# A change to a kernel

A Trainium2 kernel in raw Bass. Each change is traced through the code before it is run; then its result is given, and at the end why.

## The inputs

From the reference program:

~~~python
D_MODEL = 1024
BATCH = 1
SEQ = 1024
DEPTH = 1
GRID_W = 64
HEAD_DIM = 64
D_MIX = D_MODEL
A_HEADS = 8
A_KV_HEADS = 2
B_HEADS = 8
A_WIDTH = A_HEADS * HEAD_DIM
A_KV_WIDTH = A_KV_HEADS * HEAD_DIM
B_WIDTH = B_HEADS * HEAD_DIM
SPLITS = (A_WIDTH, A_KV_WIDTH, A_KV_WIDTH, A_WIDTH, B_WIDTH, B_WIDTH, B_WIDTH, B_WIDTH)
D_IN = sum(SPLITS)
Q_BLOCK = 128
AXIS_DIM = HEAD_DIM // 2
ROPE_PAIRS = AXIS_DIM // 2
ROPE_THETA = 10000.0
NA_KH = 8
NA_KW = 16
NA_COL_BLOCK = 16
NA_BAND = NA_COL_BLOCK + NA_KW
EPS = 1e-6
A_HEAD_DIM = 64
A_WIDTH_2 = A_HEADS * A_HEAD_DIM
DECAY_LORA = 64
ICLR_LORA = 64
DECAY_SCALE = 0.6065306597
GN_EPS = 64e-5
QK_NOPE_DIM = 64
QK_ROPE_DIM = 32
V_HEAD_DIM = 64
Q_LORA_RANK = 256
KV_LORA_RANK = 128
B_WIDTH_2 = B_HEADS * V_HEAD_DIM
NORM_EPS = 1e-6
N_BRANCHES = 2
SHIFT_COLS = 3 * A_WIDTH_2 + DECAY_LORA + ICLR_LORA
IN_COLS = SHIFT_COLS + A_WIDTH_2 + Q_LORA_RANK + KV_LORA_RANK + QK_ROPE_DIM + B_WIDTH_2 + N_BRANCHES * D_MODEL
def setup_inputs(seed=0):
    out = dict(first_inputs(seed))
    for name, value in second_inputs(seed + 1).items():
        if name != "x":
            out[name + "_2"] = value
    return out
def setup_inputs(seed=0):
    import zlib
    import numpy as np
    out = dict(_drawn_inputs(seed))
    spreads = {}
    factors = {'norm_gain': 8.0,
     'q_norm_a': 8.0,
     'k_norm_a': 8.0,
     'na_rpb': 8.0,
     'b_gate_2': 8.0,
     'k_k_2': 49.144,
     'gn_bias_2': 58.593,
     'g_q_2': 8.0,
     'g_kv_2': 7.947,
     'w0_2': 3.376,
     'w_decay_up_2': 6.012,
     'w_iclr_up_2': 2.888,
     'k_a_2': 8.0,
     'gn_gain_2': 8.0}
    for name, (base, spread) in spreads.items():
        noise = np.random.default_rng([zlib.crc32(name.encode()), seed]).standard_normal(out[name].shape)
        drawn = base * np.exp(spread * noise) if base else spread * noise
        out[name] = __import__('jax').numpy.asarray(drawn.astype(out[name].dtype))
    for name, factor in factors.items():
        out[name] = (out[name] * factor).astype(out[name].dtype)
    return out
~~~

## The kernel

This version passes the check below. Parts that the changes do not touch are left out, as marked.

~~~python
from contextlib import ExitStack
import numpy as np
import concourse.bass as bass
from concourse import mybir
F = mybir.dt.float32
R = mybir.dt.float32r
I32 = mybir.dt.int32
ALU = mybir.AluOpType
ACT = mybir.ActivationFunctionType
X = mybir.AxisListType.X
KB = 1024
T = 1024
D = 1024
NT = 8
# ... lines 15 to 19 left out
C_COS, C_SIN, C_RST = 978, 978 + 512, 978 + 1024
# ... lines 21 to 65 left out
    def __init__(self, sem, engine=None, step=1):
        self.sem, self.engine, self.step, self.n, self.at = sem, engine, step, 0, {}
    def up(self, key):
        self.n += self.step
        self.mark(key)
        if self.engine is not None:
            self.engine.last = (self.sem, self.n)
        return self.step
# ... lines 74 to 82 left out
    def end(self, phase):
        self.at[phase] = self.last
# ... lines 85 to 95 left out
    def wait_ge(self, sem, value):
        if Event.tables_known and value and self.seen.get(id(sem), 0) < value:
            self.seen[id(sem)] = value
            self.engine.wait_ge(sem, value)
# ... lines 100 to 103 left out
def tile128(i):
    return slice(128 * i, 128 * i + 128)
def half512(half):
    return slice(512 * half, 512 * half + 512)
def build(nc, a, out):
    ctx = ExitStack()
    with ctx:
        EVENTS = []
        def event(name, engine=None, step=1):
            EVENTS.append(Event(ctx.enter_context(nc.semaphore(name)), engine, step))
            return EVENTS[-1]
        def landing(name):
            return event("d_" + name, None, 16)
        BASE = nc.sbuf_base + (-nc.sbuf_base) % 32
        count = [0]
        def sb(shape, dt, offset):
            count[0] += 1
            return nc.alloc_sbuf_tensor_at(f"t{count[0]}", shape, dt, offset=BASE + offset)
        PE, ACTE, DVE, POOL = Engine(), Engine(), Engine(), Engine()
        EVERY = (PE, ACTE, DVE, POOL)
        ps_all = ctx.enter_context(nc.psum_tensor("ps", [128, 4096], F))
        banks = [ps_all[:, 512 * i:512 * (i + 1)] for i in range(8)]
        ALL = tuple(range(8))
        HIGH = tuple(range(6))
        where = {}
        def psum(key):
            return banks[where.get(key, 0)]
        RA, RW, RC, RS, W0 = 0, 64 * KB, 104 * KB, 108 * KB, 114 * KB
        AH = sb([128, 8, T], R, RA)
        AL = sb([128, 8, T], R, RA + 32 * KB)
        WST = sb([128, 2048], F, RW)
        WHI = [sb([128, 2048], R, RW + (8 + 8 * i) * KB) for i in range(2)]
        WLO = [sb([128, 2048], R, RW + (24 + 8 * i) * KB) for i in range(2)]
# ... lines 137 to 143 left out
        RSM = sb([128, 16], F, RS + 4160)
        RIN = sb([128, 16], F, RS + 4224)
        GST = sb([128, 256], F, RS + 4928)
# ... lines 147 to 149 left out
        MIXA = sb([128, 8, 512], F, W0)
# ... lines 151 to 165 left out
        MIXB = sb([128, 8, 512], F, W0 + 16 * KB)
        QH = sb([128, 2, T], R, W0 + 32 * KB)
        QL = sb([128, 2, T], R, W0 + 40 * KB)
        KH = sb([128, 2, T], R, W0 + 48 * KB)
        KL = sb([128, 2, T], R, W0 + 56 * KB)
        VB = sb([128, 8, 256], F, W0 + 64 * KB)
        BI = sb([128, 4, 14, 64], F, W0 + 72 * KB)
        SBN = [sb([128, 640], F, W0 + 86 * KB + 2560 * i) for i in range(3)]
        XN = sb([128, 8, D], F, W0)
        XR = sb([128, 8, D], F, W0 + 32 * KB)
# ... lines 176 to 182 stand in the diff
        RST = sb([128, 512], F, W0 + 18 * KB)
        KA1 = sb([128, 4], F, W0 + 20 * KB)
# ... lines 185 to 210 left out
        slots = [Slot(n) for n in range(2)]
# ... lines 212 to 244 left out
            return t_.rearrange("p (c t) -> p c t", t=64)
        def dram(name, shape):
# ... lines 247 to 253 stand in the diff
        cn_d = dram("compressed_spill", [T, 416])
        zb_d = dram("zb_spill", [4, 128, T])
        y_d = dram("recurrence_spill", [4, 128, T])
        xv = a["x"].rearrange("a (i p) c -> i p (a c)", p=128)
        wplan = []
        w1 = a["w_in"].rearrange("a k n -> (a k) n")
        w2 = a["w_in_2"]
        wo1 = a["w_out"].rearrange("a k n -> (a k) n")
# ... lines 262 to 274 left out
        for pair in PAIRS:
# ... lines 276 to 283 left out
        for c in range(0, 1024, 256):
            wplan.append(([a["w_o_2"][:, c:c + 256]], 8, 256))
        def wsize(b):
# ... lines 287 to 299 stand in the diff
        d_y = [landing(f"y{n}") for n in range(2)]
        d_ga = [landing(f"ga{n}") for n in range(2)]
        d_ya = [landing(f"ya{n}") for n in range(4)]
        def by(engine, *those):
            return [event(n, engine) for n in those]
        dense_mm, tile_tr, vec_tr, head_tr, score_mm, prob_tr, value_mm, out_mm = by(
            PE, "dense_mm", "tile_tr", "vec_tr", "head_tr", "score_mm", "prob_tr", "value_mm", "out_mm")
        prep_mm, turn_tr, gram_mm, inv_mm, plan_mm, chain_mm, norm_mm, lat_tr = by(
            PE, "prep_mm", "turn_tr", "gram_mm", "inv_mm", "plan_mm", "chain_mm", "norm_mm", "lat_tr")
        w_hi, square, tile_hi, qkv_out, rope_sq, gate_a, split_hi, head_q, prob, prob_hi, value_hi, value_t = by(
            ACTE, "w_hi", "square", "tile_hi", "qkv_out", "rope_sq", "gate_a", "split_hi", "head_q", "prob", "prob_hi", "value_hi", "value_t")
        qk_hi, v_out, g_out, g_silu, dense_out, prep_a, inv_a, plan_a, norm_a, lat_a, merge_a = by(
            ACTE, "qk_hi", "v_out", "g_out", "g_silu", "dense_out", "prep_a", "inv_a", "plan_a", "norm_a", "lat_a", "merge_a")
        w_lo_v, norm_v, tile_lo, rope_v, gain_v, split_lo, head_k, top, prob_lo, attn_v, pos_v, vec_v, value_lo = by(
            DVE, "w_lo_v", "norm_v", "tile_lo", "rope_v", "gain_v", "split_lo", "head_k", "top", "prob_lo", "attn_v", "pos_v", "vec_v", "value_lo")
        qk_lo, mixed_v, resid_v, prep_v, gram_v, inv_v, plan_v, chain_v, norm2_v, lat_v, merge_v = by(
            DVE, "qk_lo", "mixed_v", "resid_v", "prep_v", "gram_v", "inv_v", "plan_v", "chain_v", "norm2_v", "lat_v", "merge_v")
        half_p, w_lo, power_p, rope_p, zero_p, bias_p, prep_p, lat_p = by(
            POOL, "half_p", "w_lo", "power_p", "rope_p", "zero_p", "bias_p", "prep_p", "lat_p")
        class Weights:
# ... lines 320 to 322 left out
            def fetch_next(self):
                n = self.ready + (self.coming is not None)
                if n < len(wplan) and self.coming is None:
                    if self.fetch:
                        self.fetch(n)
                    self.coming = [n, 0]
# ... lines 329 to 340 left out
            def enter(self):
                self.b += 1
                if self.ready <= self.b:
                    self.fetch_next()
                    self.split(True)
                self.fetch_next()
# ... lines 347 to 358 stand in the diff
        A_ITEMS = [(kv, h, i) for kv in range(2) for i in range(NT) for h in range(4)]
        B_ITEMS = {(hh, inner): [(hh, h, i, inner) for h in range(4) for i in ((2, 3, 4, 5) if inner else (0, 1, 6, 7))]
                   for hh in range(2) for inner in range(2)}
# ... lines 362 to 457 left out
        def pe_program(e, w):
            held = [[] for _ in range(8)]
            rot = [0]
            def bank_at(key, b, *emptied):
                for ev, k in held[b]:
                    w.wait_ge(*ev[k])
                held[b] = list(emptied)
                where[key] = b
                return banks[b]
            def bank(key, choice, *emptied):
                rot[0] += 1
                return bank_at(key, choice[rot[0] % len(choice)], *emptied)
            wt = Weights(left=lambda b: dense_mm.mark(("block", b)))
            def enter():
                wt.enter()
                b = wt.b
                w.wait_ge(*w_hi[b, wlast(b)])
                w.wait_ge(*w_lo[b, wlast(b) if b else 1])
                if b == 0:
                    w.wait_ge(*w_lo_v[3])
                return wview(WHI, b), wview(WLO, b)
# ... lines 479 to 488 left out
            def by_tokens(dst, i, hi, lo, kt, key, acts=(AH, AL), ready=None):
                product(dst, [(acts[0][:, k, tile128(i)], acts[1][:, k, tile128(i)]) for k in range(kt)],
                        [(hi[:, k, :], lo[:, k, :]) for k in range(kt)], key, ready)
# ... lines 492 to 494 left out
            def turn_tile(phase, i, src):
                for g in range(2):
                    key = (phase, i, g)
                    ps = bank(key, ALL, (tile_hi, key), (tile_lo, key))
                    for k in range(4):
                        m = e.transpose(ps[:, tile128(k)], src[:, 512 * g + 128 * k:512 * g + 128 * k + 128], ident)
                    m.then_inc(tile_tr.sem, tile_tr.up(key))
# ... lines 502 to 646 left out
            for hh in range(2):
                for what in "qk":
                    hi, lo = enter()
# ... lines 650 to 655 left out
                hi, lo = enter()
                for i in range(NT):
                    ps = bank(("v", hh, i), ALL, (v_out, (hh, i)))
                    by_tokens(ps[:, 0:256], i, hi, lo, 8, ("v", hh, i))
                wt.leave()
# ... lines 661 to 667 stand in the diff
                            m = e.matmul(ps, AL[:, k, tile128(i)], hi[:, k, :], start=False, stop=k == 7)
                            if k == 7:
                                m.then_inc(dense_mm.sem, dense_mm.up(("gb", hh, i)))
                            yield
                gate_parts = gate_work()
                def between(n):
                    for _ in range(0 if n % 2 else 4):
                        next(gate_parts, None)
                for inner in range(2):
                    def scores(item, ps, z):
                        _, h, i, inner = item
# ... lines 679 to 690 left out
                    def values(item, k):
                        _, h, i, inner = item
                        w.wait_ge(*v_out[hh, NT - 1])
                        return VB[:, window(i, inner)[1] // 128 + k, 64 * h:64 * h + 64]
                    attention(FIRST_Z["b", hh, inner], B_ITEMS[hh, inner], lambda item: [128] * 4 + ([64] if item[3] else []),
                              scores, values, (SBN, SBN), between, (6, 6))
                for _ in gate_parts:
# ... lines 698 to 705 stand in the diff
                    if g:
                        w.wait_ge(*mixed_v["gated", i])
                    for k in range(4):
# ... lines 709 to 728 stand in the diff
                        yield
                    elif what == "mm":
                        b = wt.b
                        hi, lo = wview(WHI, b), wview(WLO, b)
# ... lines 733 to 738 stand in the diff
                            else:
                                turned("n", 4 * key[3] + 3)
# ... lines 741 to 1028 left out
            for x, (br, n) in enumerate(MERGES):
                hi, lo = enter()
# ... lines 1031 to 1045 left out
            for n in range(4):
                hi, lo = enter()
                for i in range(NT):
# ... lines 1049 to 1052 left out
                    by_tokens(ps[:, 0:256], i, hi, lo, 8, ("wo", n, i), ready=ready)
                wt.leave()
        def act_program(e, w):
# ... lines 1056 to 1071 stand in the diff
            w.wait_ge(*d_x[0]["in"])
            norm_square("x", 0, XS[0][:, :], JUNK[:, :], 0)
# ... lines 1074 to 1134 left out
            def attention(z0, items, width, bufs, between=None):
                pbuf, tbuf = bufs
                n_items = len(items)
                biased = 64 <= z0 < 128
                for n in range(n_items + 2):
                    if n < n_items:
                        z, wd = z0 + n, width(items[n])
                        p = pbuf[z % len(pbuf)][:, 0:wd]
                        w.wait_ge(*top[z])
                        if n >= len(pbuf) and not biased:
                            w.wait_ge(*prob_tr[z - len(pbuf), (width(items[n - len(pbuf)]) - 1) // 512])
                        src = p if biased else ps_all[:, 1024 * (z % 2):1024 * (z % 2) + wd]
                        e.activation(p, src, ACT.Exp, bias=NMX[:, z % 16:z % 16 + 1], scale=1.0, accum_out=RSM[:, z % 16:z % 16 + 1]).then_inc(
                            prob.sem, prob.up(z))
                    if 1 <= n <= n_items and width(items[n - 1]) > 512:
                        z, wd = z0 + n - 1, width(items[n - 1])
                        w.wait_ge(*prob_tr[z, 1])
                        if n - 1 >= len(tbuf) and not biased:
                            w.wait_ge(*value_mm[z - len(tbuf)])
                        rows, cols = (64, 128) if wd == 576 else (128, wd - 512)
                        e.activation(tbuf[z % len(tbuf)][0:rows, 512:512 + cols], psum(("t", z, 1))[0:rows, 0:cols], ACT.Copy).then_inc(
                            prob_hi.sem, prob_hi.up((z, 1)))
                    if between:
                        between(n)
            def paired(P, pbuf, tbuf, otbuf, between=None):
                for n in range(-1, len(P) + 2):
# ... lines 1161 to 1169 left out
                    if n + 1 < len(P):
# ... lines 1171 to 1174 left out
                        e.activation(pbuf[z % 2][:, 0:wd], ps_all[:, 1024 * (z % 2):1024 * (z % 2) + wd], ACT.Exp, bias=NMX[:, z % 16:z % 16 + 1],
                                     scale=1.0, accum_out=RSM[:, z % 16:z % 16 + 1]).then_inc(prob.sem, prob.up(z))
# ... lines 1177 to 1203 left out
            for hh in range(2):
# ... lines 1205 to 1217 left out
                for i in range(NT):
                    wt.tick(12)
                    w.wait_ge(*dense_mm["v", hh, i])
                    e.activation(VB[:, i, :], psum(("v", hh, i))[:, 0:256], ACT.Copy).then_inc(v_out.sem, v_out.up((hh, i)))
                wt.leave()
                wt.enter()
                def gate_work(hh=hh):
# ... lines 1225 to 1236 stand in the diff
                        next(gate_parts, None)
                if hh:
                    for i in range(NT):
                        w.wait_ge(*g_out[0, i])
                        e.activation(MIXB[:, i, 256:512], MIXB[:, i, 256:512], ACT.Silu).then_inc(g_silu.sem, g_silu.up((1, i)))
                for inner in range(2):
                    attention(FIRST_Z["b", hh, inner], B_ITEMS[hh, inner], lambda item: 576 if item[3] else 512, (SBN, SBN), between)
                for _ in gate_parts:
                    pass
                wt.leave()
# ... lines 1247 to 1284 stand in the diff
                        st = STG[stage_of(key)]
                        if key[0] == "c":
# ... lines 1287 to 1290 left out
                        e.activation(o, i, ACT.Copy).then_inc(dense_out.sem, dense_out.up(key))
            def unit(il, u):
# ... lines 1293 to 1395 left out
                yield STAGE_US
                yield NORM_US
# ... lines 1398 to 1403 stand in the diff
                il.fill(3)
            il.units_all()
# ... lines 1406 to 1473 left out
                    e.activation(ZT[:, :], ZT[:, :], ACT.Silu).then_inc(lat_a.sem, lat_a.up(("zt", k)))
# ... lines 1475 to 1513 left out
        def dve_program(e, w):
            wt = Weights()
            def first_weights():
                for p in (0, 2, 3):
                    o = slice(512 * p, 512 * p + 512)
                    w.wait_ge(*w_hi[0, p])
                    e.tensor_tensor(WLO[0][:, o], WST[:, o], WHI[0][:, o].bitcast(F), ALU.subtract).then_inc(w_lo_v.sem, w_lo_v.up(p))
            def mean_square(phase, i, c0):
                w.wait_ge(*square[phase, i])
                e.tensor_scalar(STAT[:, c0 + 8 + i:c0 + 9 + i], STAT[:, c0 + i:c0 + i + 1], 1.0 / D, 1e-6, ALU.mult, ALU.add).then_inc(
                    norm_v.sem, norm_v.up(("ms", phase, i)))
            def normed(phase, i, src, dst, gain, c0, key):
# ... lines 1526 to 1537 stand in the diff
                normed("x", i, XS[i][:, :], XS[i][:, :], GAIN1[:, :], 0, ("x", i))
            def rope_stat(n, j0):
                return STAT[:, j0 + 64 + 32 * n:j0 + 64 + 32 * n + 8 * HEADS[n][1]]
# ... lines 1541 to 1631 left out
            def attention(z0, items, width, bufs, stat, out_of, between=None):
                pbuf, tbuf = bufs
                n_items = len(items)
                biased = 64 <= z0 < 128
                for n in range(n_items + 2):
                    if n < n_items:
                        stat(items[n], z0 + n, n)
                    if 1 <= n <= n_items:
                        z, wd = z0 + n - 1, min(512, width(items[n - 1]))
                        w.wait_ge(*prob_tr[z, 0])
                        if n - 1 >= len(tbuf) and not biased:
                            w.wait_ge(*value_mm[z - len(tbuf)])
                        e.tensor_copy(tbuf[z % len(tbuf)][:, 0:wd], psum(("t", z, 0))[:, 0:wd]).then_inc(prob_lo.sem, prob_lo.up((z, 0)))
                    if n >= 2:
                        z = z0 + n - 2
                        c = slice(z % 16, z % 16 + 1)
                        w.wait_ge(*prob[z])
                        e.reciprocal(RIN[:, c], RSM[:, c]).then_inc(attn_v.sem, attn_v.up((z, "sum")))
                        w.wait_ge(*value_mm[z])
                        w.wait_ge(*attn_v[z, "sum"])
                        o, gate = out_of(items[n - 2])
                        if gate is None:
                            e.tensor_scalar(o, psum(("o", z))[:, 0:64], RIN[:, c], None, ALU.mult).then_inc(attn_v.sem, attn_v.up((z, "out")))
                        else:
                            w.wait_ge(*gate)
                            e.scalar_tensor_tensor(out=o, in0=psum(("o", z))[:, 0:64], scalar=RIN[:, c], in1=o, op0=ALU.mult, op1=ALU.mult).then_inc(
                                attn_v.sem, attn_v.up((z, "out")))
                    if between:
                        between(n)
# ... lines 1661 to 1727 left out
            for hh in range(2):
                for q in EVERY:
                    w.wait_ge(*q[("attention b", 0) if hh else "attention a"])
                for what in "qk":
                    wt.enter()
                    for c in range(2):
                        for half in range(2):
                            key = (what, hh, c, half)
                            hi, lo = ((QH, QL), (KH, KL))["qk".index(what)]
                            w.wait_ge(*qk_hi[key])
                            e.scalar_tensor_tensor(out=lo[:, c, half512(half)], in0=psum(key), scalar=0.125 if what == "q" else 1.0,
                                                   in1=hi[:, c, half512(half)].bitcast(F), op0=ALU.mult, op1=ALU.subtract).then_inc(
                                qk_lo.sem, qk_lo.up(key))
                    wt.leave()
# ... lines 1742 to 1748 stand in the diff
                        _, h, i, inner = item
                        wd, _, j0 = window(i, inner)
                        p = SBN[z % 3][:, 0:wd]
                        w.wait_ge(*score_mm[z])
                        w.wait_ge(*value_mm[z - 3] if n >= 3 else (value_mm[z0 - 1] if z0 > 64 else (None, 0)))
# ... lines 1754 to 1756 left out
                        e.tensor_tensor(p, ps_all[:, 1024 * (z % 2):1024 * (z % 2) + wd], BI[:, h, j0:j0 + wd // 64, :].rearrange("p r c -> p (r c)"),
                                        ALU.add).then_inc(attn_v.sem, attn_v.up((z, "biased")))
                        w.wait_ge(*attn_v[z, "biased"])
                        maximum(p, z)
                    def gated_b(item):
                        _, h, i, _ = item
# ... lines 1763 to 1797 stand in the diff
            tile_rest("n", 7)
            DVE.end("norms")
            for q in EVERY:
                w.wait_ge(*q["norms"])
            for i in range(NT):
                w.wait_ge(*d_x[i]["spill"])
# ... lines 1804 to 1814 left out
            def unit(il, u):
# ... lines 1816 to 1823 left out
                BD = S.BD
# ... lines 1825 to 2004 left out
                e.tensor_tensor(YT[:, :], YT[:, :], ZAT[:, :], ALU.mult).then_inc(*normal("gated"))
# ... lines 2006 to 2063 left out
                e.tensor_scalar(CN[:, i, 256:384], CN[:, i, 256:384], STAT[:, 97 + 2 * i:98 + 2 * i], None, ALU.mult).then_inc(*latent(("cn", i)))
# ... lines 2065 to 2164 left out
            for n in range(4):
                wt.enter()
                for i in range(NT):
                    if n == 3:
# ... lines 2169 to 2173 left out
                        e.tensor_tensor(OT[:, i, :], OT[:, i, :], X2[:, i, :], ALU.add).then_inc(*merged(("out", i)))
                wt.leave()
        def pool_program(e, w):
            e.dma_start(CST[:, :], a["consts"][:, 0:C_END]).then_inc(d_cst.sem, d_cst.up("all"))
            e.memset(HALF[:, :], -0.5).then_inc(half_p.sem, half_p.up("all"))
            def part(b, p):
                if b == 0 and p != 1:
# ... lines 2181 to 2189 stand in the diff
                e.tensor_tensor(dst, src, HALF[:, 0:n], ALU.pow).then_inc(power_p.sem, power_p.up(key))
            def norm_power(phase, i, c0):
                w.wait_ge(*norm_v["ms", phase, i])
                power(STAT[:, c0 + 16 + i:c0 + 17 + i], STAT[:, c0 + 8 + i:c0 + 9 + i], 1, (phase, i))
# ... lines 2194 to 2230 left out
            for hh in range(2):
# ... lines 2232 to 2246 left out
                def gate_work():
                    for _ in range(64):
                        wt.tick(1.5)
                        yield
                gate_parts = gate_work()
# ... lines 2252 to 2262 left out
                for _ in gate_parts:
                    pass
                wt.leave()
# ... lines 2266 to 2289 stand in the diff
                        yield
            def first_columns(n, u):
                if u % 4 == 0:
# ... lines 2293 to 2295 left out
                    e.memset(slots[n].FV[:, 0:1], 0.0).then_inc(zero_p.sem, zero_p.up((u, "previous")))
            def unit(il, u):
# ... lines 2298 to 2367 left out
                yield STAGE_US
                yield NORM_US
# ... lines 2370 to 2375 stand in the diff
                il.fill(3)
            il.units_all()
# ... lines 2378 to 2433 left out
        def sp_program(e, w):
# ... lines 2435 to 2451 left out
            def tile_load(dst, src, i, key):
                e.dma_start(dst, src).then_inc(d_x[i].sem, d_x[i].up(key))
# ... lines 2454 to 2458 left out
            e.dma_start(COS[:, :, :], a["consts"][:, C_COS:C_COS + 512].rearrange("p (i c) -> p i c", c=64)).then_inc(d_cos.sem, d_cos.up("all"))
            e.dma_start(SIN[:, :, :], a["consts"][:, C_SIN:C_SIN + 512].rearrange("p (i c) -> p i c", c=64)).then_inc(d_sin.sem, d_sin.up("all"))
# ... lines 2461 to 2486 left out
            for hh in range(2):
# ... lines 2488 to 2503 left out
                wt.leave()
                wt.enter()
# ... lines 2506 to 2538 stand in the diff
                        yield
                    elif what == "store":
# ... lines 2541 to 2566 left out
            def unit(il, u):
# ... lines 2568 to 2594 left out
                w.wait_ge(*norm2_v[u, "gated"])
                e.dma_start(y_d[j][:, TU * h:TU * h + TU], S.YT[:, :]).then_inc(d_y[n].sem, d_y[n].up(u))
# ... lines 2597 to 2602 stand in the diff
                    w.wait_ge(*prep_v["wa", h - 2])
                load_shifted(h % 2, 0, slots[h % 2].FR, 12, h, ("wa", h))
# ... lines 2605 to 2613 left out
            e.dma_start(CN[:, :, :], cn_d.rearrange("(i p) c -> p i c", p=128)).then_inc(d_cn.sem, d_cn.up("all"))
# ... lines 2615 to 2687 left out
        block = ctx.enter_context(nc.Block())
# ... lines 2689 to 2722 left out
~~~

## The check

Each version is built for the chip and then run in the instruction-level simulator with its race detector on. The run must end, and the outputs must be finite and agree with the reference within bounds. A version can fail by a data race, a semaphore race, a deadlock, NaN or inf, wrong values, a read of memory that it has not written, or a refusal by the build. The simulator fills memory that was never written with NaN and refuses most reads of bytes that still belong to an earlier tile.

## Change 1, to the kernel above

~~~diff
--- before.py
+++ after.py
@@ -176,7 +176,8 @@
         FG = sb([128, D], F, W0 + 64 * KB)
         JK2 = sb([128, D], F, W0 + 68 * KB)
         GAIN2 = sb([128, D], F, W0 + 72 * KB)
-        G0 = sb([128, 8, 256], F, W0 + 76 * KB)
+        WHI.append(sb([128, 2048], R, W0 + 76 * KB))
+        WLO.append(sb([128, 2048], R, W0 + 84 * KB))
         STG = [sb([128, T], F, W0 + 4 * i * KB) for i in range(3)]
         WA = sb([128, T], F, W0 + 12 * KB)
         LW = sb([128, 512], F, W0 + 16 * KB)
@@ -247,7 +248,6 @@
             return nc.dram_tensor(name, shape, F, kind="Internal").ap()
         rpb_d = dram("rpb_pad", [120, 128])
         bias_d = dram("rpb_rows", [120, 64, 64])
-        g0_d = dram("gate_spill", [T, 256])
         x2_d = dram("x2_spill", [T, D])
         feat_d = dram("feat_spill", [13, 128, T])
         zg_d = dram("zgate_spill", [20, 128, T])
@@ -287,13 +287,18 @@
             return wplan[b][1] * wplan[b][2]
         def wlast(b):
             return (wsize(b) - 1) // 512
+        OUT1 = 13
+        def wslot(b):
+            return 2 if b == OUT1 + 3 else (b + (b > OUT1 + 3)) % 2
+        def wbefore(b):
+            return next((x for x in range(b - 1, -1, -1) if wslot(x) == wslot(b)), None)
         def wview(pair, b):
-            return pair[b % 2][:, 0:wsize(b)].rearrange("p (k c) -> p k c", k=wplan[b][1])
+            return pair[wslot(b)][:, 0:wsize(b)].rearrange("p (k c) -> p k c", k=wplan[b][1])
         d_cst, d_gain, d_w, d_cos, d_sin, d_qg, d_kg, d_vec, d_posi, d_rpb = (landing(n) for n in (
             "cst", "gain", "w", "cos", "sin", "qg", "kg", "vec", "posi", "rpb"))
         d_x = [landing(f"x{i}") for i in range(NT)]
         d_bias = [landing(f"bias{h}") for h in range(4)]
-        d_g0, d_fg, d_rst, d_lw, d_cn, d_zt, d_gp = (landing(n) for n in ("g0", "fg", "rst", "lw", "cn", "zt", "gp"))
+        d_fg, d_rst, d_lw, d_cn, d_zt, d_gp = (landing(n) for n in ("fg", "rst", "lw", "cn", "zt", "gp"))
         d_stage = [landing(f"stage{i}") for i in range(3)]
         d_f = [[landing(f"{m}{n}") for m in ("fr", "fk", "fv")] for n in range(2)]
         d_za = [landing(f"za{n}") for n in range(2)]
@@ -347,12 +352,15 @@
                 self.ticks = [0, 0]
             def tick(self, products):
                 self.ticks[0] += products
-                while self.coming is not None and self.coming[0] <= self.b + 1 and self.ticks[0] >= 20 + 9 * self.ticks[1]:
+                while self.coming is not None and self.coming[0] <= self.b + (2 if self.b == OUT1 + 1 else 1) and self.ticks[0] >= 20 + 9 * self.ticks[1]:
                     self.ticks[1] += 1
                     self.split(False)
-            def leave(self):
-                if self.left:
-                    self.left(self.b)
+                    if self.b == OUT1 + 1:
+                        self.fetch_next()
+            def leave(self, *others):
+                for b in (*others, self.b):
+                    if self.left:
+                        self.left(b)
                 if self.ready == self.b + 1:
                     self.split(True)
         HEADS = ((512, 2), (0, 4), (256, 4))
@@ -661,7 +669,7 @@
                 hi, lo = enter()
                 def gate_work(hi=hi, lo=lo, hh=hh):
                     for i in range(NT):
-                        ps = bank_at(("gb", hh, i), 7, (g_out, (hh, i)))[:, 0:256]
+                        ps = bank_at(("gb", hh, i), 7, (g_out, (hh, i)), *([(mixed_v, ("gated", i))] if hh else []))[:, 0:256]
                         for k in range(8):
                             e.matmul(ps, AH[:, k, tile128(i)], hi[:, k, :], start=k == 0, stop=False)
                             e.matmul(ps, AH[:, k, tile128(i)], lo[:, k, :], start=False, stop=False)
@@ -698,8 +706,8 @@
                     pass
                 wt.leave()
                 PE.end(("attention b", hh))
-            for i in range(NT):
-                for g, src in enumerate((MIXA, MIXB)):
+            for g, src in enumerate((MIXA, MIXB)):
+                for i in range(NT):
                     key = ("m", i, g)
                     ps = bank(key, ALL, (tile_hi, key), (tile_lo, key))
                     w.wait_ge(*attn_v[127, "out"])
@@ -709,20 +717,22 @@
                         m = e.transpose(ps[:, tile128(k)], src[:, i, tile128(k)], ident)
                     m.then_inc(tile_tr.sem, tile_tr.up(key))
             PE.end("mixed turned")
-            for n in range(4):
+            for n in range(2):
                 hi, lo = enter()
                 for i in range(NT):
                     ps = bank(("wo1", n, i), ALL, (resid_v, (n, i)))
                     turned("m", i)
                     by_tokens(ps[:, 0:256], i, hi, lo, 8, ("wo1", n, i))
-                    if n == 3 and 1 < i:
-                        w.wait_ge(*norm_v["n", i - 2])
-                        turn_tile("n", i - 2, XN[:, i - 2, :])
-                wt.leave()
-            for i in (6, 7):
-                w.wait_ge(*norm_v["n", i])
-                turn_tile("n", i, XN[:, i, :])
-            PE.end("norms")
+                wt.leave()
+            parts = [enter(), enter()]
+            for i in range(NT):
+                ps = bank(("wo1", 2, i), ALL, (resid_v, (2, i)))
+                for n, (hi, lo) in enumerate(parts):
+                    by_tokens(ps[:, 256 * n:256 * n + 256], i, hi, lo, 8, ("wo1", 2 + n, i))
+                if 1 < i:
+                    w.wait_ge(*norm_v["n", i - 2])
+                    turn_tile("n", i - 2, XN[:, i - 2, :])
+            wt.leave(OUT1 + 2)
             def dense(il):
                 for what, key, k in dense_walk(il, wt):
                     if what == "pause":
@@ -733,6 +743,12 @@
                         if k == 0:
                             w.wait_ge(*w_hi[b, wlast(b)])
                             w.wait_ge(*w_lo[b, wlast(b)])
+                            if key in (("c", 0, 0, 2), ("c", 0, 1, 0)):
+                                late = 6 if key[2] == 0 else 7
+                                w.wait_ge(*norm_v["n", late])
+                                turn_tile("n", late, XN[:, late, :])
+                                if late == 7:
+                                    PE.end("norms")
                             ps = bank(key, (6, 7), (dense_out, key))
                             if key[0] == "c":
                                 turned("n", 4 * key[2] + key[3])
@@ -1056,16 +1072,21 @@
             def part(b, p):
                 o = slice(512 * p, min(512 * p + 512, wsize(b)))
                 w.wait_ge(*d_w[b])
-                if b > 1:
-                    w.wait_ge(*dense_mm["block", b - 2])
-                e.activation(WHI[b % 2][:, o], WST[:, o], ACT.Copy).then_inc(w_hi.sem, w_hi.up((b, p)))
+                if wbefore(b) is not None:
+                    w.wait_ge(*dense_mm["block", wbefore(b)])
+                if wslot(b) == 2:
+                    for q in EVERY:
+                        w.wait_ge(*q["attention b", 1])
+                e.activation(WHI[wslot(b)][:, o], WST[:, o], ACT.Copy).then_inc(w_hi.sem, w_hi.up((b, p)))
             wt = Weights(part=part)
+            def tile_part(phase, i, g):
+                key = (phase, i, g)
+                w.wait_ge(*tile_tr[key])
+                e.activation(AH[:, 4 * g:4 * g + 4, tile128(i)], psum(key).rearrange("p (k c) -> p k c", c=128), ACT.Copy).then_inc(
+                    tile_hi.sem, tile_hi.up(key))
             def tile_parts(phase, i):
                 for g in range(2):
-                    key = (phase, i, g)
-                    w.wait_ge(*tile_tr[key])
-                    e.activation(AH[:, 4 * g:4 * g + 4, tile128(i)], psum(key).rearrange("p (k c) -> p k c", c=128), ACT.Copy).then_inc(
-                        tile_hi.sem, tile_hi.up(key))
+                    tile_part(phase, i, g)
             def norm_square(phase, i, src, junk, c0):
                 w.wait_ge(*ACTE.last or (None, 0))
                 e.activation(junk, src, ACT.Square, accum_out=STAT[:, c0 + i:c0 + i + 1]).then_inc(square.sem, square.up((phase, i)))
@@ -1225,12 +1246,16 @@
                     for i in range(NT):
                         for k in range(8):
                             wt.tick(1.5)
-                            yield
+                            if k < 7:
+                                yield
                         w.wait_ge(*dense_mm["gb", hh, i])
-                        if hh and i:
-                            w.wait_ge(*d_g0[i - 1])
-                        e.activation(GST[:, :] if hh else MIXB[:, i, 256:512], psum(("gb", hh, i))[:, 0:256], ACT.Copy).then_inc(
-                            g_out.sem, g_out.up((hh, i)))
+                        if hh:
+                            if i:
+                                w.wait_ge(*mixed_v["gated", i - 1])
+                            e.activation(GST[:, :], psum(("gb", hh, i))[:, 0:256], ACT.Tanh, scale=0.5).then_inc(g_out.sem, g_out.up((hh, i)))
+                        else:
+                            e.activation(MIXB[:, i, 256:512], psum(("gb", hh, i))[:, 0:256], ACT.Copy).then_inc(g_out.sem, g_out.up((hh, i)))
+                        yield
                 gate_parts = gate_work()
                 def between(n):
                     for _ in range(0 if n % 2 else 4):
@@ -1247,38 +1272,36 @@
                 ACTE.end(("attention b", hh))
             for q in EVERY:
                 w.wait_ge(*q["attention b", 1])
-            w.wait_ge(*d_g0["in"])
-            for i in range(NT):
-                e.activation(G0[:, i, :], G0[:, i, :], ACT.Silu).then_inc(g_silu.sem, g_silu.up((0, i)))
-            for i in range(NT):
-                tile_parts("m", i)
-            for n in range(4):
+            for g in range(2):
+                for i in range(NT):
+                    tile_part("m", i, g)
+            for n in range(2):
                 wt.enter()
                 for i in range(NT):
                     wt.tick(12)
-                    if n == 3:
-                        w.wait_ge(*resid_v[3, i])
-                        norm_square("n1", i, XR[:, i, :], JK2[:, :], 24)
-                        if i:
-                            w.wait_ge(*norm_v["final", i - 1])
-                            norm_square("n2", i - 1, XR[:, i - 1, :], JK2[:, :], 48)
-                        if i > 1:
-                            tile_parts("n", i - 2)
-                wt.leave()
+                wt.leave()
+            wt.enter()
+            wt.enter()
+            for i in range(NT):
+                wt.tick(24)
+                w.wait_ge(*resid_v[2, i])
+                norm_square("n1", i, XR[:, i, :], JK2[:, :], 24)
+                if i:
+                    w.wait_ge(*norm_v["final", i - 1])
+                    norm_square("n2", i - 1, XR[:, i - 1, :], JK2[:, :], 48)
+                if i > 1:
+                    tile_parts("n", i - 2)
+            wt.leave()
             w.wait_ge(*norm_v["final", 7])
             norm_square("n2", 7, XR[:, 7, :], JK2[:, :], 48)
-            tile_parts("n", 6)
-            tile_parts("n", 7)
             ACTE.end("norms")
-            for q in EVERY:
-                w.wait_ge(*q["norms"])
-            for i in range(NT):
-                w.wait_ge(*d_x[i]["spill"])
             def dense(il):
                 for what, key, k in dense_walk(il, wt):
                     if what == "pause":
                         yield
                     elif what == "out":
+                        if key in (("c", 0, 0, 2), ("c", 0, 1, 0)):
+                            tile_parts("n", 6 if key[2] == 0 else 7)
                         w.wait_ge(*dense_mm[key])
                         if before_stage(key):
                             w.wait_ge(*d_stage[stage_of(key)][before_stage(key)])
@@ -1398,6 +1421,10 @@
                 yield NORM_US
             il = Interleave(dense, unit)
             il.need("f", 12)
+            for q in EVERY:
+                w.wait_ge(*q["norms"])
+            for i in range(NT):
+                w.wait_ge(*d_x[i]["spill"])
             for h in range(4):
                 w.wait_ge(*prep_v["wa shift", h])
                 e.activation(WA[0:64, TU * h:TU * h + TU], slots[h % 2].FR[0:64, 1:TU + 1], ACT.Tanh).then_inc(prep_a.sem, prep_a.up(("wa", h)))
@@ -1526,12 +1553,14 @@
                 w.wait_ge(*power_p[phase, i])
                 e.scalar_tensor_tensor(out=dst, in0=src, scalar=STAT[:, c0 + 16 + i:c0 + 17 + i], in1=gain, op0=ALU.mult, op1=ALU.mult).then_inc(
                     norm_v.sem, norm_v.up(key))
+            def tile_rest_part(phase, i, g):
+                key = (phase, i, g)
+                w.wait_ge(*tile_hi[key])
+                e.tensor_tensor(AL[:, 4 * g:4 * g + 4, tile128(i)], psum(key).rearrange("p (k c) -> p k c", c=128),
+                                AH[:, 4 * g:4 * g + 4, tile128(i)].bitcast(F), ALU.subtract).then_inc(tile_lo.sem, tile_lo.up(key))
             def tile_rest(phase, i):
                 for g in range(2):
-                    key = (phase, i, g)
-                    w.wait_ge(*tile_hi[key])
-                    e.tensor_tensor(AL[:, 4 * g:4 * g + 4, tile128(i)], psum(key).rearrange("p (k c) -> p k c", c=128),
-                                    AH[:, 4 * g:4 * g + 4, tile128(i)].bitcast(F), ALU.subtract).then_inc(tile_lo.sem, tile_lo.up(key))
+                    tile_rest_part(phase, i, g)
             def first_norm(i):
                 mean_square("x", i, 0)
                 w.wait_ge(*d_gain["1"])
@@ -1742,7 +1771,22 @@
                 wt.enter()
                 wt.leave()
                 wt.enter()
-                wt.leave()
+                def gate_work():
+                    for i in range(NT):
+                        for _ in range(7):
+                            yield
+                        w.wait_ge(*g_out[1, i])
+                        e.scalar_tensor_tensor(out=GST[:, :], in0=GST[:, :], scalar=1.0, in1=psum(("gb", 1, i))[:, 0:256], op0=ALU.add, op1=ALU.mult).then_inc(
+                            mixed_v.sem, mixed_v.up(("gate", i)))
+                        w.wait_ge(*mixed_v["gate", i])
+                        o = MIXB[:, i, 0:256]
+                        e.scalar_tensor_tensor(out=o, in0=GST[:, :], scalar=0.5, in1=o, op0=ALU.mult, op1=ALU.mult).then_inc(
+                            mixed_v.sem, mixed_v.up(("gated", i)))
+                        yield
+                gate_parts = gate_work() if hh else iter(())
+                def between(n):
+                    for _ in range(4 if n % 2 else 0):
+                        next(gate_parts, None)
                 for inner in range(2):
                     z0 = FIRST_Z["b", hh, inner]
                     def biased_row(item, z, n):
@@ -1763,35 +1807,43 @@
                         return MIXB[:, i, 64 * (4 * hh + h):64 * (4 * hh + h) + 64], g_silu[1, i] if hh else None
                     if inner:
                         DVE.end(("biases", hh))
-                    attention(z0, B_ITEMS[hh, inner], lambda item: 576 if item[3] else 512, (SBN, SBN), biased_row, gated_b)
+                    attention(z0, B_ITEMS[hh, inner], lambda item: 576 if item[3] else 512, (SBN, SBN), biased_row, gated_b, between)
+                for _ in gate_parts:
+                    pass
+                wt.leave()
                 DVE.end(("attention b", hh))
             for q in EVERY:
                 w.wait_ge(*q["attention b", 1])
+            for g in range(2):
+                for i in range(NT):
+                    tile_rest_part("m", i, g)
+            def residual(n, width, i):
+                xs = XR[:, i, 256 * n:256 * n + width]
+                w.wait_ge(*dense_mm["wo1", n + width // 256 - 1, i])
+                w.wait_ge(*d_x[i]["residual"])
+                e.tensor_tensor(xs, xs, psum(("wo1", n, i))[:, 0:width], ALU.add).then_inc(resid_v.sem, resid_v.up((n, i)))
+            for n in range(2):
+                wt.enter()
+                for i in range(NT):
+                    residual(n, 256, i)
+                    wt.tick(12)
+                wt.leave()
+            wt.enter()
+            wt.enter()
             for i in range(NT):
-                w.wait_ge(*g_silu[0, i])
-                e.tensor_tensor(MIXB[:, i, 0:256], MIXB[:, i, 0:256], G0[:, i, :], ALU.mult).then_inc(mixed_v.sem, mixed_v.up(("gated", i)))
-            for i in range(NT):
-                tile_rest("m", i)
-            for n in range(4):
-                wt.enter()
-                for i in range(NT):
-                    xs = XR[:, i, 256 * n:256 * n + 256]
-                    w.wait_ge(*dense_mm["wo1", n, i])
-                    w.wait_ge(*d_x[i]["residual"])
-                    e.tensor_tensor(xs, xs, psum(("wo1", n, i))[:, 0:256], ALU.add).then_inc(resid_v.sem, resid_v.up((n, i)))
-                    if n == 3:
-                        mean_square("n1", i, 24)
-                        if i:
-                            mean_square("n2", i - 1, 48)
-                        w.wait_ge(*d_fg["all"])
-                        normed("n1", i, XR[:, i, :], XR[:, i, :], FG[:, :], 24, ("final", i))
-                        if i:
-                            w.wait_ge(*d_gain["2"])
-                            w.wait_ge(*PE["mixed turned"])
-                            normed("n2", i - 1, XR[:, i - 1, :], XN[:, i - 1, :], GAIN2[:, :], 48, ("n", i - 1))
-                        if i > 1:
-                            tile_rest("n", i - 2)
-                wt.leave()
+                residual(2, 512, i)
+                mean_square("n1", i, 24)
+                if i:
+                    mean_square("n2", i - 1, 48)
+                w.wait_ge(*d_fg["all"])
+                normed("n1", i, XR[:, i, :], XR[:, i, :], FG[:, :], 24, ("final", i))
+                if i:
+                    w.wait_ge(*d_gain["2"])
+                    w.wait_ge(*PE["mixed turned"])
+                    normed("n2", i - 1, XR[:, i - 1, :], XN[:, i - 1, :], GAIN2[:, :], 48, ("n", i - 1))
+                if i > 1:
+                    tile_rest("n", i - 2)
+            wt.leave()
             mean_square("n2", 7, 48)
             normed("n2", 7, XR[:, 7, :], XN[:, 7, :], GAIN2[:, :], 48, ("n", 7))
             tile_rest("n", 6)
@@ -2181,9 +2233,12 @@
                     return
                 o = slice(512 * p, min(512 * p + 512, wsize(b)))
                 w.wait_ge(*w_hi[b, p])
-                if b > 1:
-                    w.wait_ge(*dense_mm["block", b - 2])
-                e.tensor_tensor(WLO[b % 2][:, o], WST[:, o], WHI[b % 2][:, o].bitcast(F), ALU.subtract).then_inc(w_lo.sem, w_lo.up((b, p)))
+                if wbefore(b) is not None:
+                    w.wait_ge(*dense_mm["block", wbefore(b)])
+                if wslot(b) == 2:
+                    for q in EVERY:
+                        w.wait_ge(*q["attention b", 1])
+                e.tensor_tensor(WLO[wslot(b)][:, o], WST[:, o], WHI[wslot(b)][:, o].bitcast(F), ALU.subtract).then_inc(w_lo.sem, w_lo.up((b, p)))
             wt = Weights(part=part)
             def power(dst, src, n, key):
                 w.wait_ge(*half_p["all"])
@@ -2266,24 +2321,21 @@
                 POOL.end(("attention b", hh))
             for q in EVERY:
                 w.wait_ge(*q["attention b", 1])
-            for n in range(4):
+            for n in range(2):
                 wt.enter()
                 for i in range(NT):
                     wt.tick(12)
-                    if n == 3:
-                        norm_power("n1", i, 24)
-                        if i:
-                            norm_power("n2", i - 1, 48)
-                wt.leave()
+                wt.leave()
+            wt.enter()
+            wt.enter()
+            for i in range(NT):
+                norm_power("n1", i, 24)
+                if i:
+                    norm_power("n2", i - 1, 48)
+                wt.tick(24)
+            wt.leave()
             norm_power("n2", 7, 48)
             POOL.end("norms")
-            for q in EVERY:
-                w.wait_ge(*q["norms"])
-            for i in range(NT):
-                w.wait_ge(*d_x[i]["spill"])
-            for n, S in enumerate(slots):
-                e.memset(S.BD[:, :, :], 0.0).then_inc(zero_p.sem, zero_p.up((n, "bd")))
-                e.memset(S.BF[:, :, :], 0.0).then_inc(zero_p.sem, zero_p.up((n, "bf")))
             def dense(il):
                 for what, key, k in dense_walk(il, wt):
                     if what == "pause":
@@ -2370,6 +2422,13 @@
                 yield NORM_US
             il = Interleave(dense, unit)
             il.need("f", 12)
+            for q in EVERY:
+                w.wait_ge(*q["norms"])
+            for i in range(NT):
+                w.wait_ge(*d_x[i]["spill"])
+            for n, S in enumerate(slots):
+                e.memset(S.BD[:, :, :], 0.0).then_inc(zero_p.sem, zero_p.up((n, "bd")))
+                e.memset(S.BF[:, :, :], 0.0).then_inc(zero_p.sem, zero_p.up((n, "bf")))
             for h in range(4):
                 if h == 0:
                     e.memset(slots[0].FR[:, 0:1], 0.0).then_inc(zero_p.sem, zero_p.up(("wa", "previous")))
@@ -2506,33 +2565,25 @@
                 for i in range(NT):
                     for _ in range(8):
                         wt.tick(1.5)
-                    if hh:
-                        w.wait_ge(*g_out[1, i])
-                        e.dma_start(g0_d[tile128(i), :], GST[:, :]).then_inc(d_g0.sem, d_g0.up(i))
                 wt.leave()
             for q in EVERY:
                 w.wait_ge(*q["attention b", 1])
-            w.wait_ge(*d_g0[7])
-            e.dma_start(G0[:, :, :], g0_d.rearrange("(i p) c -> p i c", p=128)).then_inc(d_g0.sem, d_g0.up("in"))
             for i in range(NT):
                 tile_load(XR[:, i, :], xv[i], i, "residual")
             e.dma_start(FG[:, :], a["final_norm_gain"].partition_broadcast(128)).then_inc(d_fg.sem, d_fg.up("all"))
             e.dma_start(GAIN2[:, :], a["g_pre_2"].partition_broadcast(128)).then_inc(d_gain.sem, d_gain.up("2"))
-            for n in range(4):
+            for n in range(2):
                 wt.enter()
                 for i in range(NT):
                     wt.tick(12)
-                    if n == 3:
-                        w.wait_ge(*norm_v["final", i])
-                        tile_load(x2_d[tile128(i), :], XR[:, i, :], i, "spill")
-                wt.leave()
-            for q in EVERY:
-                w.wait_ge(*q["norms"])
+                wt.leave()
+            wt.enter()
+            wt.enter()
             for i in range(NT):
-                w.wait_ge(*d_x[i]["spill"])
-            e.dma_start(RST[:, :], a["consts"][:, C_RST:C_RST + 512]).then_inc(d_rst.sem, d_rst.up("all"))
-            e.dma_start(LW[0:64, :], a["w_decay_up_2"]).then_inc(d_lw.sem, d_lw.up("w"))
-            e.dma_start(LW[64:128, :], a["w_iclr_up_2"]).then_inc(d_lw.sem, d_lw.up("all"))
+                wt.tick(24)
+                w.wait_ge(*norm_v["final", i])
+                tile_load(x2_d[tile128(i), :], XR[:, i, :], i, "spill")
+            wt.leave()
             def dense(il):
                 for what, key, k in dense_walk(il, wt):
                     if what == "pause":
@@ -2597,6 +2648,13 @@
                 yield NORM_US
             il = Interleave(dense, unit)
             il.need("f", 12)
+            for q in EVERY:
+                w.wait_ge(*q["norms"])
+            for i in range(NT):
+                w.wait_ge(*d_x[i]["spill"])
+            e.dma_start(RST[:, :], a["consts"][:, C_RST:C_RST + 512]).then_inc(d_rst.sem, d_rst.up("all"))
+            e.dma_start(LW[0:64, :], a["w_decay_up_2"]).then_inc(d_lw.sem, d_lw.up("w"))
+            e.dma_start(LW[64:128, :], a["w_iclr_up_2"]).then_inc(d_lw.sem, d_lw.up("all"))
             for h in range(4):
                 if h > 1:
                     w.wait_ge(*prep_a["wa", h - 2])
~~~

### Trace

1. The hunks in the diff's order.
   - `G0` goes. `WHI[2]` takes W0+76..84 KiB, `WLO[2]` W0+84..92 KiB.
   - `g0_d` and `d_g0` go. `wslot` and `wbefore` replace `b % 2` and `b - 2`.
   - `tick` may split two blocks ahead at b = 14; `leave` marks several blocks.
   - The bank 7 gate for hh = 1 is also held by `mixed_v["gated", i]`.
   - "m" transposes run g outside, i inside.
   - wo1 columns 2 and 3 share a 512-wide bank. Tiles 6 and 7 of "n" turn inside the dense walk.
   - ACT: Tanh into `GST`; DVE: gate product into `MIXB[:, i, 0:256]`.
   - ACT, POOL and SP cross the "norms" barrier after `il.need("f", 12)`; memsets and the RST/LW loads move with it.

2. Slots. `wslot` gives 13→1, 14→0, 15→1, 16→2, 17→0, 18→1. `wbefore` gives 15→13, 16→None, 17→14, 18→15. PE calls `wt.leave(OUT1 + 2)` at b = 16, marking block 15 and then 16 after both blocks' matmuls. Part 17 waits for block 14, part 18 for block 15. Every reuse has its last reader.

3. Is slot 2 free when written? Its 76..92 KiB overlaps `BI` (72..86) and `SBN` (86..93.5). ACT and POOL both run `if wslot(b) == 2: for q in EVERY: w.wait_ge(*q["attention b", 1])`. `GAIN2` ends at 76. `SBN` already reached 93.5, so the extent does not grow. Later slot memsets wait for PE's "norms", which follows block 16's products.

4. Fetch walk. At enter 14, 15 is coming. Ticks of 12 over eight trips give 96; thresholds 20, 29, 38, 47 split block 15, then `self.fetch_next()` brings 16, split at 56, 65, 74, 83. Block 17 then comes but fails `17 <= 16`. The two enters find both blocks ready. Ticks of 24 split 17 into slot 0, which waits for block 14, marked before PE enters 15. PE does not tick in these loops: its leave(14) completes 15, enter(15) makes 16 coming, enter(16) completes it. No engine's count drifts.

5. Gate arithmetic. ACT writes tanh(x/2) to `GST`; DVE forms (tanh + 1)·x, then 0.5·that·`MIXB`. This is x·sigmoid(x) times the hh = 0 output. Columns 0:256 belong to hh = 0, and DVE waited for its own "attention b", 0 at the start of hh = 1. Between the two DVE operations stands `w.wait_ge(*mixed_v["gate", i])`; the Trainium skill's VectorE page demands such a wait. One PSUM input is read in the first, none in the second.

6. Can `GST` or bank 7 be overwritten early? Tanh i waits for `mixed_v["gated", i - 1]`. DVE waits for `g_out[1, i]` before reading bank 7, so ACT and DVE do not meet there, and PE's next group waits for both events. The PSUM page's collision rule is met.

7. Could this new triangle deadlock? ACT and PE advance four steps on even n, DVE four on odd n. Gate 0: PE and ACT finish it on call 8, n = 2; DVE on call 8, n = 3. PE needs "gated" 0 at n = 4. DVE's trip 3 needs score 3, first transpose 2 and value 1. The PE attention body is left out; with the same staging as ACT and DVE, by its n = 4 hook it has issued at least these. Middle: inner 0 has 18 trips, 36 calls; gate 4 ends on call 40, at inner 1 n = 0 for PE and ACT, n = 1 for DVE. Last: call 64, n = 12 and 13. ACT now waits for gb on call 8 itself instead of the next one; by then it has issued prob up to n and prob_hi up to n-1, all that PE needs to reach that hook.

8. "m" turns. PE, ACT and DVE all use g outside and i inside, so the counts of `tile_tr`, `tile_hi` and `tile_lo` agree. For g = 1 PE waits for `mixed_v["gated", i]`. The keys used by `turned("m", i)` remain.

9. The shared bank. Columns 0:256 complete before 256:512 begin in program order. The second group's start clears bits but not data, by the PSUM page, and the first group is not continued. DVE reads after `dense_mm["wo1", 2 + 512 // 256 - 1, i]`, index 3, the later product. For n = 0 and 1 the index is n. The bank holds on `(resid_v, (2, i))`, which exists.

10. AH and AL reuse. Tile i-2 of "n" is transposed after both products of tile i, hence after both products of i-2. ACT overwrites AH only after that `tile_tr`. With 3 banks per trip, tile i-2's g = 1 bank was wo1 i-2's, released by DVE two trips before. XN overwrites MIXA/MIXB after `PE["mixed turned"]`.

11. Late tiles. Before ("c",0,0,2) PE turns tile 6; the product itself needs tile 2. Before ("c",0,1,0) it turns tile 7; the product needs tile 4. ACT calls `tile_parts` before waiting for that product, so a bank 6 or 7 held by tile 6's hi and lo is released without needing the product. DVE runs `tile_rest("n", 6)` and 7 before its barrier, and PE reaches `PE.end("norms")` without DVE's later work. The walk's order lies in left-out lines; the keys show "c" tested for tiles 0.. upward, and nothing printed puts an "f" key first.

12. Early dense writes. `STG` occupies W0+0..12 KiB, exactly XN tiles 0, 1, 2. ACT writes it after `dense_mm[key]`, and PE transposed those tiles earlier in its FIFO of matmuls. Tiles 6 and 7 are at 24..32 KiB, untouched by STG. `WA`, `LW`, `RST`, the slots and `FR` are written only behind the moved "norms" waits. XR being spilled starts at 32 KiB, and the `d_x` spill waits moved with them.

13. Moved memsets. `zero_p` still counts bd and bf before ("wa","previous"), since the new code stands before that loop; no printed POOL dense action raises it. Removed `d_g0` waits guarded only removed buffers. ACT's "norms" mark now precedes its AH writes of tiles 6 and 7; those products are guarded by `turned("n", ...)`, not by that mark.

14. Weighing: no fault found in the printed lines. The riskiest new access is ACT's Tanh into `GST` with DVE reading bank 7 under the attention pipeline, closed by `mixed_v["gated", i - 1]`, `g_out[1, i]` and the added bank hold. Residual risk lies in the unseen PE attention order and dense walk. The forecast is a pass.

Verdict before the run: it passes the check (chance of passing: 81 in 100).

### Result

The version passed the check. It also gave the right result on a Trainium2 chip.

## Why change 1 passed

A near version deadlocked:

~~~text
DeadlockException: Deadlock detected!
simulate(): machine quiescent with 21 timeline(s) still parked — deadlock:
  core 0 I-1170: parked on SemWait { wait: SyncWait { sync_type: semaphore, id: 148, ant_name: Some("tile_tr"), wait_mode: sem_ge_imm, wait_value: Some(48), wait_reg: None }, receive_overhead_ns: 8 }
  core 0 I-16240: parked on SemWait { wait: SyncWait { sync_type: semaphore, id: 165, ant_name: Some("tile_hi"), wait_mode: sem_ge_imm, wait_value: Some(45), wait_reg: None }, receive_overhead_ns: 12 }
[cut]
~~~

From that version to this one:

~~~diff
--- before.py
+++ after.py
@@ -2337,11 +2337,4 @@
             norm_power("n2", 7, 48)
             POOL.end("norms")
-            for q in EVERY:
-                w.wait_ge(*q["norms"])
-            for i in range(NT):
-                w.wait_ge(*d_x[i]["spill"])
-            for n, S in enumerate(slots):
-                e.memset(S.BD[:, :, :], 0.0).then_inc(zero_p.sem, zero_p.up((n, "bd")))
-                e.memset(S.BF[:, :, :], 0.0).then_inc(zero_p.sem, zero_p.up((n, "bf")))
             def dense(il):
                 for what, key, k in dense_walk(il, wt):
@@ -2430,4 +2423,11 @@
             il = Interleave(dense, unit)
             il.need("f", 12)
+            for q in EVERY:
+                w.wait_ge(*q["norms"])
+            for i in range(NT):
+                w.wait_ge(*d_x[i]["spill"])
+            for n, S in enumerate(slots):
+                e.memset(S.BD[:, :, :], 0.0).then_inc(zero_p.sem, zero_p.up((n, "bd")))
+                e.memset(S.BF[:, :, :], 0.0).then_inc(zero_p.sem, zero_p.up((n, "bf")))
             for h in range(4):
                 if h == 0:
@@ -2585,11 +2585,4 @@
                 tile_load(x2_d[tile128(i), :], XR[:, i, :], i, "spill")
             wt.leave()
-            for q in EVERY:
-                w.wait_ge(*q["norms"])
-            for i in range(NT):
-                w.wait_ge(*d_x[i]["spill"])
-            e.dma_start(RST[:, :], a["consts"][:, C_RST:C_RST + 512]).then_inc(d_rst.sem, d_rst.up("all"))
-            e.dma_start(LW[0:64, :], a["w_decay_up_2"]).then_inc(d_lw.sem, d_lw.up("w"))
-            e.dma_start(LW[64:128, :], a["w_iclr_up_2"]).then_inc(d_lw.sem, d_lw.up("all"))
             def dense(il):
                 for what, key, k in dense_walk(il, wt):
@@ -2656,4 +2649,11 @@
             il = Interleave(dense, unit)
             il.need("f", 12)
+            for q in EVERY:
+                w.wait_ge(*q["norms"])
+            for i in range(NT):
+                w.wait_ge(*d_x[i]["spill"])
+            e.dma_start(RST[:, :], a["consts"][:, C_RST:C_RST + 512]).then_inc(d_rst.sem, d_rst.up("all"))
+            e.dma_start(LW[0:64, :], a["w_decay_up_2"]).then_inc(d_lw.sem, d_lw.up("w"))
+            e.dma_start(LW[64:128, :], a["w_iclr_up_2"]).then_inc(d_lw.sem, d_lw.up("all"))
             for h in range(4):
                 if h > 1:
~~~

The riskiest place is the "norms" barrier. `PE.end("norms")` now sits inside PE's dense walk, before `("c", 0, 1, 0)`, and ACT's `tile_parts` for tiles 6 and 7 sit inside ACT's walk. Those walks need weight blocks which SP fetches and POOL splits into `WLO`. In the passing version SP and POOL wait for `q["norms"]` only after `il.need("f", 12)`, so they serve the dense walk first. The memsets and the `RST` and `LW` loads stay behind the barrier.

The near version kept that barrier before `dense` on POOL and SP. Turns of x, m and n give 16 + 16 + 16 = 48, so `tile_tr` 48 is PE's "norms" mark. `tile_hi` 45 is 44 + 1, the first half of tile 6, which `tile_rest("n", 6)` awaits on DVE. ACT therefore never wrote tile 6.

Likely ACT stood in `w.wait_ge(*d_w[b])` for block 18, which SP fetches only in its own walk, behind the barrier. The message does not name that wait, and the walk's lines are left out. The deciding rule comes from the code: an engine may wait at a barrier only after issuing all work that the barrier's marks need. The changed lines and the message agree on it.

The trace in hindsight. The forecast was right. Step 11 came nearest: it followed PE, ACT and DVE to tiles 6 and 7, but never asked whether SP and POOL feed the walk before waiting for PE's mark. Step 14 accordingly named another access as riskiest.

Step 13 is false in "guarded only removed buffers": `d_g0[i - 1]` also guarded `GST`, which stays; `mixed_v["gated", i - 1]` replaces it. Step 10 is false for trips 2 and 3 in "tile i-2's g = 1 bank was wo1 i-2's": there the bank last held wo1 column 1's tiles 4 and 7.

Steps 7 and 11 rested on left-out lines; the pass settles both against deadlock in the simulator and on the chip run.

To carry over. When an engine's barrier mark moves into a later loop, list every engine that feeds that loop with loads or weight parts, and check that none of them waits for the mark before doing the feeding that the mark needs.
